# A change to a kernel

A Trainium2 kernel in Tile for eight cores. Each change is traced through the code before it is run; then its result is given, and at the end why.

## The inputs

From the reference program:

~~~python
D_MODEL = 1024
BATCH = 1
SEQ = 512
DEPTH = 1
CHUNK = 64
Q_BLOCK = 128
FOX_HEADS = 8
FOX_HEAD_DIM = 64
FOX_WIDTH = FOX_HEADS * FOX_HEAD_DIM
MLSTM_HEADS = 4
MLSTM_INNER = D_MODEL
MLSTM_V_DIM = MLSTM_INNER // MLSTM_HEADS
MLSTM_QK_DIM = MLSTM_V_DIM // 2
CONV_WIDTH = 4
D_FF = -(-(8 * D_MODEL) // (3 * 256)) * 256
FOX_FORGET_BIAS = 3.0
MLSTM_FORGET_BIAS = 3.0
LN_EPS = 1e-5
IN_SPLITS = (FOX_WIDTH, FOX_WIDTH, FOX_WIDTH, FOX_HEADS,
             MLSTM_INNER, MLSTM_INNER, MLSTM_HEADS, MLSTM_HEADS, MLSTM_INNER,
             D_MODEL, D_MODEL)
D_IN = sum(IN_SPLITS)
kernel_name = "hybrid_fox_mlstm_adaln_deepnorm_block"
_first_inputs = setup_float32
_narrow_inputs = setup_float32
~~~

The reference program's inputs, by name, type and shape, before any split over the cores:

~~~text
x: bfloat16 [1, 512, 1024]
c: bfloat16 [1, 1024]
w_ada: bfloat16 [1, 1024, 6144]
b_ada: bfloat16 [1, 6144]
w_in: bfloat16 [1, 1024, 6672]
b_in: bfloat16 [1, 6672]
conv_w: bfloat16 [1, 4, 1024]
conv_b: bfloat16 [1, 1024]
w_mq: bfloat16 [1, 4, 256, 128]
w_mk: bfloat16 [1, 4, 256, 128]
mh_norm_g: bfloat16 [1, 1024]
w_pa: bfloat16 [1, 512, 1024]
w_pb: bfloat16 [1, 1024, 1024]
w_out: bfloat16 [1, 1024, 1024]
ln1_g: bfloat16 [1, 1024]
ln1_b: bfloat16 [1, 1024]
w_ffn_in: bfloat16 [1, 1024, 5632]
w_ffn_down: bfloat16 [1, 2816, 1024]
ln2_g: bfloat16 [1, 1024]
ln2_b: bfloat16 [1, 1024]
~~~

## The kernel

This version passes the check below. Parts that the changes do not touch are left out, as marked.

~~~python
from concourse import mybir
import concourse.bass as bass
from concourse.libnrt import PhysicalAddress, get_dma_mask_from_physical, logical_to_physical_core_id
from concourse.kernels.custom_comms.operand import DstId, remote_transfer
BF = mybir.dt.bfloat16
F32 = mybir.dt.float32
AF = mybir.ActivationFunctionType
OP = mybir.AluOpType
AX = mybir.AxisListType
ET = mybir.EngineType
G = [list(range(8))]
ALPHA = 2.0 ** 0.25
EPS = 1e-5
C_FQ, C_FK, C_FV, C_FF = 0, 512, 1024, 1536
C_MU, C_MV, C_MI, C_MF, C_MO = 1544, 2568, 3592, 3596, 3600
C_GA, C_GB = 4624, 5648
def input_shard_spec():
    a = ("core_a", "core_b", "hbm")
    h = ("core_a", "core_b")
    return {
# ... lines 21 to 28 stand in the diff
        "w_pa": (None, None, a),
        "w_ffn_down": (None, a, None),
    }
def kernel(tc, ins, outs):
    nc = tc.nc
    SP, ACT, DVE, PE, PL = nc.sync, nc.scalar, nc.vector, nc.tensor, nc.gpsimd
    ds = bass.ds
    with tc.sbuf_pool(name="sb", bufs=1) as p, tc.psum_pool(name="ps", bufs=1) as pp:
        def T(name, shape, dt=BF, tag=None):
            return p.tile(shape, dt, name=name, tag=tag or name)
        def B(name, dt=F32):
            return pp.tile([128, 512], dt, name=name, tag="b", bufs=8)
        def after(inst, on):
# ... lines 42 to 54 stand in the diff
        oall = T("oall", [128, 2, 8, 256])
# ... lines 56 to 64 stand in the diff
                i = names.index(nm)
# ... lines 66 to 94 stand in the diff
            PL.memset(ident[:], 0.0)
            PL.affine_select(out=ident[:], in_=ident[:], compare_op=OP.not_equal, fill=1.0, base=0,
                             pattern=[[-1, 128]], channel_multiplier=1)
            identf = T("identf", [128, 128], F32)
            PL.memset(identf[:], 0.0)
            PL.affine_select(out=identf[:], in_=identf[:], compare_op=OP.not_equal, fill=1.0, base=0,
# ... lines 101 to 103 left out
            PL.memset(wn[:, :, 192:194], 0.0)
            warm = T("warm", [1, 1], F32)
            DVE.memset(warm[:], 0.0)
            nhalf = T("nhalf", [128, 4], F32)
            DVE.memset(nhalf[:], -0.5)
            onesf = T("onesf", [128, 128], F32)
            DVE.memset(onesf[:], 1.0)
            zeros = T("zeros", [128, 512])
# ... lines 112 to 119 stand in the diff
            DVE.memset(self_[:], 0.0)
            rows = T("rows", [40, 128])
            DVE.memset(rows[:], 0.0)
# ... lines 123 to 145 stand in the diff
                for i, src in enumerate(srcs):
                    DVE.bn_stats(st[:, 6 * i:6 * i + 6], src)
                DVE.tensor_copy(st[0:64, w:2 * w], st[64:128, 0:w])
                DVE.tensor_copy(st[64:128, w:2 * w], st[0:64, 0:w])
                mv = T("mv" + nm, [128, 2], F32)
# ... lines 151 to 159 stand in the diff
            ACT.activation(sc_th[:], cT[:], AF.Tanh, scale=0.5)
            cs1 = T("cs1", [128, 1], F32)
# ... lines 162 to 169 stand in the diff
                for j in range(n):
                    PE.matmul(ps[:, j:j + 1], lhsT=wada[:, 128 * (lo + j):128 * (lo + j + 1)], rhs=cs[:],
                              start=True, stop=True)
                part = T(f"modp{lo}", [128, n], F32)
                ACT.copy(part[:], ps[:, 0:n])
                return part
            def mod_sum(lo, n, allp):
                mod = T(f"mod{lo}", [128, n], F32)
                DVE.tensor_reduce(mod[:], allp[:].rearrange("p r f -> p f r"), axis=AX.X, op=OP.add)
                DVE.tensor_tensor(out=mod[:], in0=mod[:], in1=badaT[:, lo:lo + n], op=OP.add)
                return mod
            def norm_gather(src, mv, rs, nm, names2, mid=None):
# ... lines 182 to 187 left out
                for i, (lo, hi) in enumerate(((0, 128), (128, 512))):
                    ps = B("psT" + nm, BF)
                    for j in range(lo, hi, 128):
                        PE.transpose(ps[:, j - lo:j - lo + 128], n_[:, j:j + 128], ident[:])
                    last = (ACT.copy if i else DVE.tensor_copy)(nT[:, lo:hi], ps[:, 0:hi - lo])
                    if i == 0 and mid:
                        mid()
                    waits.append(exch(names2[i], nT[:, lo:hi], **AG))
                return waits, last
            psb = B("psbada")
            PE.matmul(psb[:, 0:48], lhsT=bada[:], rhs=ident[0:48, 0:48], start=True, stop=True)
            ACT.copy(badaT[:], psb[:, 0:48])
# ... lines 200 to 205 stand in the diff
            w_h[1]()
            tri = T("tri", [128, 128])
            PL.memset(tri[:], 1.0)
            PL.affine_select(out=tri[:], in_=tri[:], compare_op=OP.is_ge, fill=0.0, base=0,
                             pattern=[[1, 128]], channel_multiplier=-1)
            maskneg = T("maskneg", [128, 128])
            PL.memset(maskneg[:], 0.0)
            PL.affine_select(out=maskneg[:], in_=maskneg[:], compare_op=OP.is_ge, fill=-1e30, base=0,
                             pattern=[[-1, 128]], channel_multiplier=1)
            qaug = T("qaug", [128, 512])
            PL.memset(qaug[64:128, :], 1.0)
            wqk = oall[:, 0, :, 0:128]
# ... lines 218 to 332 stand in the diff
                      start=True, stop=False, skip_group_check=True)
            for q in range(2):
                for s_ in (1, 2, 3):
                    PE.matmul(nF[:, :, s_:4], lhsT=ones[:, 0:128], rhs=nh[:, q, :, 0:4 - s_], start=False,
# ... lines 337 to 349 stand in the diff
            DVE.tensor_copy(nFs[:], psC[:, 4:8])
            psr = B("psrow")
# ... lines 352 to 408 stand in the diff
                ps = psS[i] = B("psS")
                w = 128 * (i + 1)
                PE.matmul(ps[:, w - 128:w], lhsT=ident[:], rhs=maskneg[:], start=True, stop=False, skip_group_check=True)
                PE.matmul(ps[:, 0:w], lhsT=qaug[:, 128 * i:w], rhs=kaug[:, 0:w], start=False, stop=True,
                          skip_group_check=True)
            nm = T("nm", [128, 4], F32)
            sm = T("sm", [128, 4], F32)
            rc = T("rc", [128, 4], F32)
            def fox_max(i):
                DVE.tensor_reduce(nm[:, i:i + 1], psS[i][:, 0:128 * (i + 1)], axis=AX.X, op=OP.max, negate=True)
# ... lines 419 to 425 left out
            def nat_mm(t):
                psns[t] = B(f"psnat{t}")
                PE.matmul(psns[t][:, 0:NW], lhsT=ones[:, 0:128], rhs=brn[:, 0:NW], start=True, stop=False)
                for k in range(8):
                    PE.matmul(psns[t][:, 0:NW], lhsT=hT[:, k, 128 * t:128 * t + 128], rhs=wn[:, k, :],
                              start=False, stop=k == 7)
            W = [T(f"W{j}", [128, 512 - 128 * j]) for j in range(4)]
            psST = [None] * 4
            def st_mm(j):
                w = 512 - 128 * j
                ps = B("psST")
                PE.matmul(ps[:, 0:w], lhsT=mkT[:, 128 * j:128 * j + 128], rhs=mqT[:, 128 * j:512], start=True, stop=True)
# ... lines 438 to 448 stand in the diff
            fox_exp(3)
            nat_mm(1)
            fox_S(2)
            ACT.copy(nat[:, 1, :], psns[1][:, 0:194])
            fox_max(2)
            fox_exp(2)
            nat_mm(2)
            fox_S(1)
            ACT.copy(nat[:, 2, :], psns[2][:, 0:194])
# ... lines 458 to 461 left out
            ACT.copy(nat[:, 3, :], psns[3][:, 0:194])
            fox_max(0)
            DVE.tensor_reduce(ecol[:], mdg[:], axis=AX.X, op=OP.add)
            DVE.tensor_tensor(out=ecol[:], in0=nFs[:], in1=ecol[:], op=OP.subtract)
# ... lines 466 to 469 left out
            psN, psD = B("psN"), B("psD")
            for i in range(4):
                for j in range(i + 1):
# ... lines 473 to 485 stand in the diff
                w = 512 - 128 * j
                for i in range(j, 4):
                    PE.transpose(ps[:, 128 * (i - j):128 * (i - j) + 128], P[i][:, 128 * j:128 * j + 128], ident[:])
                (ACT.copy if j % 2 == 0 else DVE.tensor_copy)(PT[j][:], ps[:, 0:w])
            rden = T("rden", [128, 4], F32)
            rd2 = T("rd2", [128, 4], F32)
            DVE.scalar_tensor_tensor(out=rden[:], in0=psD[:, 0:4], scalar=-1.0, in1=ecol[:], op0=OP.mult, op1=OP.max)
            DVE.tensor_tensor(out=rden[:], in0=psD[:, 0:4], in1=rden[:], op=OP.max)
            for i in (1, 0):
# ... lines 495 to 500 stand in the diff
                for k in range(8):
                    PE.matmul(psmo[:, 128 * t:128 * t + 128], lhsT=hT[:, k, 128 * t:128 * t + 128], rhs=wmo[:, k, :],
                              start=False, stop=k == 7)
            mth = T("mth", [128, 512])
            ACT.activation(mth[:], psmo[:], AF.Tanh, scale=0.5)
            w_hs()
            hb = T("hb", [128, 2], F32)
            DVE.tensor_scalar(out=hb[:], in0=bcol[:, 2:4], scalar1=0.5, scalar2=None, op0=OP.mult)
            ghalf = T("ghalf", [128, 128])
            DVE.tensor_scalar(out=ghalf[:], in0=mhg[:], scalar1=0.5, scalar2=None, op0=OP.mult)
            gth = [T("gth0", [128, 512]), T("gth1", [128, 512])]
            def gate_mm(gi, wg):
                ps = B("psg")
                for k in range(8):
                    PE.matmul(ps[:], lhsT=wg[:, k, :], rhs=hT[:, k, :], start=k == 0, stop=k == 7)
                ACT.activation(gth[gi][:], ps[:], AF.Tanh, scale=0.5, bias=hb[:, gi:gi + 1])
            gs = T("gs", [128, 4, 128])
            def gs_op(t):
                DVE.scalar_tensor_tensor(out=gs[:, t, :], in0=mth[:, 128 * t:128 * t + 128], scalar=1.0, in1=ghalf[:],
# ... lines 520 to 525 stand in the diff
                    PE.matmul(psO[0:64, 128 * i:128 * i + 128], lhsT=nat[:, j, 128:192],
# ... lines 527 to 569 stand in the diff
            for b_ in range(4):
                PE.matmul(psya[:], lhsT=wpa[:, b_, :], rhs=atta[:, b_, :], start=b_ == 0, stop=b_ == 3)
# ... lines 572 to 577 stand in the diff
            wo = T("wo", [128, 8, 1024])
            wov = ins["w_out"][0].rearrange("(k p) f -> p k f", p=128)
            def halves(name, src):
                t_ = T(name, [128, 512])
                for hh in range(2):
                    SP.dma_start(out=t_[64 * hh:64 * hh + 64, :],
                                 in_=src[0:1, 512 * hh:512 * hh + 512].broadcast_to([64, 512]))
                return t_
            for q in range(4):
                d_ = SP.dma_start(out=wo[:, 2 * q:2 * q + 2, :], in_=wov[:, 2 * q:2 * q + 2, :])
                if q == 0:
                    after(d_, n_ready)
                if q == 2:
                    after(d_, hm_ready)
            l1g = halves("l1g", ins["ln1_g"])
            l1b = halves("l1b", ins["ln1_b"])
            SP.dma_start(out=wada[:, 3072:6144], in_=ins["w_ada"][0][:, 3072:6144])
            wf = T("wf", [128, 8, 704])
            wfv = ins["w_ffn_in"][0].rearrange("(k p) f -> p k f", p=128)
            SP.dma_start(out=wf[:, :, 0:352], in_=wfv[:, :, ds(pid * 352, 352)])
            SP.dma_start(out=wf[:, :, 352:704], in_=wfv[:, :, ds(pid * 352 + 2816, 352)])
            wd = T("wd", [128, 3, 1024], tag="D")
# ... lines 600 to 618 stand in the diff
                    for k in range(4):
                        PE.matmul(ps[:, 128 * k:128 * k + 128],
                                  lhsT=gcol[:, 4 * q + k:4 * q + k + 1].to_broadcast([128, 128]), rhs=ident[:],
                                  start=True, stop=True)
                    ACT.copy(out[:, 512 * q:512 * q + 512], ps[:])
            for hf in range(2):
                for r in range(4):
                    for k in range(8):
                        rr = 4 * hf + r
                        PE.matmul(psy[hf][:, 64 * r:64 * r + 64], lhsT=wpb[:, k, 128 * rr:128 * rr + 128],
                                  rhs=hma[:, k, :], start=k == 0, stop=k == 7)
# ... lines 630 to 677 left out
            warmup(13)
            pso = [B("pso0"), B("pso1")]
            for q in range(2):
                for a_ in range(2):
                    PE.matmul(pso[q][:, 0:256], lhsT=al[:, a_, :], rhs=x1[:, 256 * q:256 * q + 256], start=a_ == 0,
# ... lines 683 to 688 stand in the diff
            l2g = halves("l2g", ins["ln2_g"])
            l2b = halves("l2b", ins["ln2_b"])
            DVE.tensor_scalar(out=badaT[:, 32:40], in0=badaT[:, 32:40], scalar1=1.0, scalar2=None, op0=OP.add)
            mod3 = mod_sum(24, 24, moda3)
            g2h = T("g2h", [128, 8])
            DVE.tensor_copy(g2h[:], mod3[:, 16:24])
            g2bc = T("g2bc", [128, 1024])
            bcast_row(g2h, g2bc)
# ... lines 697 to 703 stand in the diff
                i_ = h2A[0][:, :, 0, h, :] if j == 0 else h2A[1][:, :, j - 1, h, :]
                DVE.tensor_scalar(out=hT2[:, k, :].rearrange("p (t r q) -> p r t q", t=4, r=8),
                                  in0=i_.rearrange("p r (t q) -> p r t q", t=4),
                                  scalar1=mod3[:, 8 + k:9 + k], scalar2=mod3[:, k:k + 1], op0=OP.mult, op1=OP.add)
# ... lines 708 to 711 left out
            for k in range(3):
                m = MS[k][1]
                DVE.tensor_tensor(out=wd[0:m, k, :], in0=wd[0:m, k, :], in1=g2bc[0:m, :], op=OP.mult)
# ... lines 715 to 733 left out
            def down_mm(ps, c, tp, ks):
                for k in ks:
                    for t in (2 * tp, 2 * tp + 1):
                        m = MS[k][1]
                        PE.matmul(ps[:, 256 * (t % 2):256 * (t % 2) + 256], lhsT=hid[0:m, k, 128 * t:128 * t + 128],
                                  rhs=wd[0:m, k, 256 * c:256 * c + 256], start=k == 0 and t % 2 == 0, stop=k == 2,
                                  skip_group_check=True)
            CS = ((0, 0), (1, 0), (0, 1), (1, 1))
            for c, (hf, q) in enumerate(CS):
# ... lines 743 to 747 left out
                for tp in range(2):
                    down_mm(pss[tp], cw, tp, (2,) if c == 0 else (0, 1, 2))
                    (ACT.copy if tp else DVE.tensor_copy)(part[:, c, 2 * tp:2 * tp + 2, :].rearrange("p t f -> p (t f)"),
                                                          pss[tp][:])
                r_waits.append(exch(f"r{c}", part[:, c], rearrange="R (S q) t f -> S (R q) t f", sizes={"S": 8}))
            for w_ in r_waits:
                w_()
            for c, (hf, q) in enumerate(CS):
                for t in range(4):
                    PE.matmul(pso[q][64 * hf:64 * hf + 64, 0:256], lhsT=rsel[:, 64 * t:64 * t + 64], rhs=recv[:, c, t, :],
# ... lines 758 to 775 stand in the diff
                (SP if hf else ACT).dma_start(out=ov[:, :, 512 * hf + 256 * i:512 * hf + 256 * i + 256],
                                              in_=oall[64 * hf:64 * hf + 64, i])
~~~

## The check

Each version is built for the chip and then run in the instruction-level simulator with its race detector on. The run must end, and the outputs must be finite and agree with the reference within bounds. A version can fail by a data race, a semaphore race, a deadlock, NaN or inf, wrong values, a read of memory that it has not written, or a refusal by the build. The simulator fills memory that was never written with NaN and refuses most reads of bytes that still belong to an earlier tile. Tile gives a tile its slot at its first write; tiles of one tag take their slots in the order in which the code first writes them, while other ready work may be reordered; a deadlock over slots is found when the kernel is built.

## Change 1, to the kernel above

~~~diff
--- before.py
+++ after.py
@@ -21,8 +21,8 @@
         "x": (None, a, None),
         "c": (None, a),
         "w_ada": (None, a, None),
-        "conv_w": (None, None, h),
-        "conv_b": (None, h),
+        "conv_w": (None, None, a),
+        "conv_b": (None, a),
         "w_mq": (None, h, None, None),
         "w_mk": (None, h, None, None),
         "mh_norm_g": (None, a),
@@ -42,13 +42,14 @@
             tc.add_manual_dep(inst.ins, on.ins.name,
                               mybir.DependencyInfo(mybir.DependencyClass.Sync, mybir.DependencyReason.DATA),
                               reason="load behind an exchange")
+        ux = T("ux", [128, 512])
         moda1 = T("moda1", [128, 8, 16], F32)
         moda2 = T("moda2", [128, 8, 8], F32)
         moda3 = T("moda3", [128, 8, 24], F32)
         hA = [T(f"hA{i}", [128, 8, n, 2, 64]) for i, n in ((0, 1), (1, 3))]
         gA = [T(f"gA{i}", [128, 8, 64]) for i in range(2)]
         atta = T("atta", [128, 4, 512])
-        hsa = T("hsa", [128, 8, 8], F32)
+        hsa = T("hsa", [128, 2, 24], F32)
         hma = T("hma", [128, 8, 64])
         h2A = [T(f"h2A{i}", [128, 8, n, 2, 64]) for i, n in ((0, 1), (1, 3))]
         recv = T("recv", [128, 4, 4, 256])
@@ -56,9 +57,9 @@
         def fl(t):
             return t[:].rearrange("p r j h t -> p r (j h t)")
         rdst = [recv[:, c] for c in range(4)]
-        names = ["moda1", "h0", "h1", "ga", "gb", "att", "hs", "hm", "moda2", "moda3", "h20", "h21", "r0", "r1", "r2", "r3", "o0", "o1"]
-        dests = [moda1[:], fl(hA[0]), fl(hA[1]), gA[0][:], gA[1][:], atta[:], hsa[:], hma[:], moda2[:], moda3[:],
-                 fl(h2A[0]), fl(h2A[1])] + rdst + [oall[:, 0], oall[:, 1]]
+        names = ["moda1", "h0", "h1", "ga", "gb", "att", "hs", "hm", "moda2", "moda3", "h20", "h21", "r0", "r1", "r2", "r3", "o0", "o1", "u"]
+        dests = [moda1[:], fl(hA[0]), fl(hA[1]), gA[0][:], gA[1][:], atta[:], hsa[:, 1], hma[:], moda2[:], moda3[:],
+                 fl(h2A[0]), fl(h2A[1])] + rdst + [oall[:, 0], oall[:, 1], ux[:]]
         with tc.collective(replica_groups=G, shared_outs=dests, sems=len(dests)) as cc, \
                 tc.manual_schedule(engines={ET.PE, ET.Activation, ET.DVE, ET.SP, ET.Pool}):
             def exch(nm, src, **kw):
@@ -66,29 +67,41 @@
                 d = dests[i]
                 inc = cc.remote_dma_broadcast_einops(d, src, remote_sem=cc.sems[i], **kw)
                 return lambda: cc.wait_inc(cc.sems[i], inc, acquire=[d])
+            def pair_send(nm, src):
+                i = names.index(nm)
+                for arm in tc.SwitchCoreId([ET.Pool]):
+                    phys = logical_to_physical_core_id(arm.logical ^ 1, arm.node_id_4, trn_type="TRN2")
+                    mask = get_dma_mask_from_physical(arm.pa.phys, phys)
+                    assert mask == 0xFFFF
+                    cc.remote_dma_fused([remote_transfer(
+                        dst_ids=[DstId(rid=arm.pa.rid, pnc=PhysicalAddress.from_phys(phys).pnc)],
+                        dma_engine_mask=mask, remote_sem=cc.sems[i].sem, src=src, dst=dests[i])])
+                return lambda: cc.wait_inc(cc.sems[i], 16, acquire=[dests[i]])
             AG = dict(repeat="R p f -> S p R f")
             TOK = dict(rearrange="R p (S t) -> S p R t", sizes={"S": 8})
             xo = T("xo", [128, 512])
             SP.dma_start(out=xo[0:64, :], in_=ins["x"][0][:, 0:512])
             ACT.dma_start(out=xo[64:128, :], in_=ins["x"][0][:, 512:1024])
             cT = T("cT", [128, 1])
-            SP.dma_start(out=cT[:], in_=ins["c"][0].rearrange("(p o) -> p o", o=1))
+            ACT.dma_start(out=cT[:], in_=ins["c"][0].rearrange("(p o) -> p o", o=1))
+            pid = SP.partition_id()
+            hd = pid // 2
             wada = T("wada", [128, 6144])
             SP.dma_start(out=wada[:, 0:2048], in_=ins["w_ada"][0][:, 0:2048])
+            win = ins["w_in"][0].rearrange("(k p) f -> p k f", p=128)
+            wmu = T("wmu", [128, 8, 128], tag="D")
+            SP.dma_start(out=wmu[:], in_=win[:, :, ds(pid * 128 + C_MU, 128)])
             bada = T("bada", [48, 128])
             SP.dma_start(out=bada[:], in_=ins["b_ada"][0].rearrange("(j p) -> j p", p=128))
             brow = T("brow", [1, 6672], tag="C")
             SP.dma_start(out=brow[:], in_=ins["b_in"][:, :])
-            win = ins["w_in"][0].rearrange("(k p) f -> p k f", p=128)
             wg16 = T("wg16", [128, 8, 16])
             SP.dma_start(out=wg16[:, :, 0:8], in_=win[:, :, C_FF:C_FF + 8])
             SP.dma_start(out=wg16[:, :, 8:16], in_=win[:, :, C_MI:C_MI + 8])
-            pid = SP.partition_id()
-            hd = pid // 2
-            wmu = T("wmu", [128, 8, 256], tag="D")
-            SP.dma_start(out=wmu[:], in_=win[:, :, ds(hd * 256 + C_MU, 256)])
-            cwr = T("cwr", [8, 128])
-            cbr = T("cbr", [1, 256])
+            cwr = T("cwr", [4, 128])
+            SP.dma_start(out=cwr[:], in_=ins["conv_w"][0])
+            cbr = T("cbr", [1, 128])
+            SP.dma_start(out=cbr[:], in_=ins["conv_b"][:, :])
             ones = T("ones", [128, 512])
             DVE.memset(ones[:], 1.0)
             ident = T("ident", [128, 128])
@@ -112,8 +125,8 @@
             DVE.memset(zeros[:], 0.0)
             epsc = T("epsc", [128, 1], F32)
             DVE.memset(epsc[:], EPS)
-            mu = T("mu", [128, 2, 516])
-            DVE.memset(mu[:, :, 0:3], 0.0)
+            mu = T("mu", [128, 516])
+            DVE.memset(mu[:, 0:3], 0.0)
             gpad = T("gpad", [128, 8], F32)
             DVE.memset(gpad[:], 0.0)
             self_ = T("self", [40, 4, 128])
@@ -123,23 +136,25 @@
             brn = T("brn", [128, 338])
             DVE.memset(brn[:], 0.0)
             DVE.memset(brn[0:1, 192:193], 1.0)
-            hcb = T("hcb", [128, 256])
+            hcb = T("hcb", [128, 128])
             DVE.memset(hcb[:], 0.0)
             vpid = DVE.partition_id()
             vhd = vpid // 2
-            def warmup(n, w=512):
-                ps = B("pswarm")
+            psw = B("pswarm")
+            def warmup(n, ps=None):
+                ps = ps or B("pswarm")
                 for _ in range(n):
-                    PE.matmul(ps[:, 0:w], lhsT=ones[:, 0:128], rhs=ones[:, 0:w], start=True, stop=True)
-            warmup(9)
-            DVE.tensor_copy(self_[:, :, 64], ident[0:40, 0:4])
-            DVE.tensor_copy(self_[:, :, 96], ident[0:40, 32:36])
+                    PE.matmul(ps[:], lhsT=ones[:, 0:128], rhs=ones[:], start=True, stop=True)
+            warmup(9, psw)
             rsel = T("rsel", [128, 320])
             rq = T("rq", [128, 16], F32)
             sela = T("sela", [40, 4, 128])
             selc = T("selc", [40, 4])
-            DVE.tensor_tensor(out=selc[:], in0=ident[0:40, 4:8], in1=ident[0:40, 36:40], op=OP.add)
-            DVE.tensor_copy(sela[:], selc[:].unsqueeze(2).to_broadcast([40, 4, 128]))
+            def sel_ops():
+                DVE.tensor_copy(self_[:, :, 64], ident[0:40, 0:4])
+                DVE.tensor_copy(self_[:, :, 96], ident[0:40, 32:36])
+                DVE.tensor_tensor(out=selc[:], in0=ident[0:40, 4:8], in1=ident[0:40, 36:40], op=OP.add)
+                DVE.tensor_copy(sela[:], selc[:].unsqueeze(2).to_broadcast([40, 4, 128]))
             def ln_stats(srcs, nm):
                 w = 6 * len(srcs)
                 st = T("st" + nm, [128, 2 * w], F32)
@@ -151,9 +166,9 @@
                 DVE.bn_aggr(mv[:], st[:])
                 return mv
             mvx = ln_stats([xo[:]], "x")
+            rsx = T("rsx", [128, 1], F32)
             vex = T("vex", [128, 1], F32)
             DVE.tensor_scalar(out=vex[:], in0=mvx[:, 1:2], scalar1=EPS, scalar2=None, op0=OP.add)
-            rsx = T("rsx", [128, 1], F32)
             PL.tensor_tensor(out=rsx[:], in0=vex[:], in1=nhalf[:, 0:1], op=OP.pow)
             ACT.activation(warm[:], warm[:], AF.Tanh)
             sc_th = T("sc_th", [128, 1], F32)
@@ -162,8 +177,6 @@
             ACT.activation(cs1[:], sc_th[:], AF.Copy, scale=0.5, bias=0.5)
             cs = T("cs", [128, 1])
             ACT.activation(cs[:], cT[:], AF.Copy, scale=cs1[:])
-            ACT.dma_start(out=cwr[:], in_=ins["conv_w"][0].rearrange("j (m p) -> (j m) p", p=128))
-            ACT.dma_start(out=cbr[:], in_=ins["conv_b"][:, :])
             badaT = T("badaT", [128, 48], F32)
             def mod_mm(lo, n):
                 ps = B("psm")
@@ -200,6 +213,8 @@
             part1 = mod_mm(0, 16)
             w_mod1 = exch("moda1", part1[:], **AG)
             w_h, h_ready = norm_gather(xo, mvx, rsx, "h", ("h0", "h1"))
+            sel_ops()
+            warmup(3, psw)
             ACT.activation(warm[:], warm[:], AF.Softplus)
             w_mod1()
             w_h[0]()
@@ -218,115 +233,90 @@
             after(SP.dma_start(out=wqk[:, :, 0:64], in_=win[:, :, ds(pid * 64 + C_FQ, 64)]), h_ready)
             SP.dma_start(out=wqk[:, :, 64:128], in_=win[:, :, ds(pid * 64 + C_FK, 64)])
             wmq = T("wmq", [128, 2, 128])
-            SP.dma_start(out=wmq[:], in_=ins["w_mq"][0, 0].rearrange("(k p) f -> p k f", p=128))
             wmk = T("wmk", [128, 2, 128])
-            SP.dma_start(out=wmk[:], in_=ins["w_mk"][0, 0].rearrange("(k p) f -> p k f", p=128))
+            own, other = (pid % 2) * 128, ((pid + 1) % 2) * 128
+            for w_, nm in ((wmk, "w_mk"), (wmq, "w_mq")):
+                SP.dma_start(out=w_[:, 0, :], in_=ins[nm][0, 0][ds(own, 128), :])
+                SP.dma_start(out=w_[:, 1, :], in_=ins[nm][0, 0][ds(other, 128), :])
             SP.dma_start(out=wn[:, :, 0:128], in_=win[:, :, ds(pid * 128 + C_MV, 128)])
             SP.dma_start(out=wn[:, :, 128:192], in_=win[:, :, ds(pid * 64 + C_FV, 64)])
             wmo = oall[:, 0, :, 128:256]
             SP.dma_start(out=wmo[:], in_=win[:, :, ds(pid * 128 + C_MO, 128)])
-            SP.dma_start(out=wada[:, 2048:3072], in_=ins["w_ada"][0][:, 2048:3072])
-            wga = oall[:, 1, :, 0:128]
-            SP.dma_start(out=wga[:], in_=win[:, :, ds(pid * 128 + C_GA, 128)])
-            wgb = oall[:, 1, :, 128:256]
-            SP.dma_start(out=wgb[:], in_=win[:, :, ds(pid * 128 + C_GB, 128)])
-            mhg = T("mhg", [128, 128])
-            SP.dma_start(out=mhg[:], in_=ins["mh_norm_g"][0:1, :].broadcast_to([128, 128]))
-            wpa = T("wpa", [128, 4, 128])
-            for r in range(8):
-                SP.dma_start(out=wpa[16 * r:16 * r + 16, :, :],
-                             in_=ins["w_pa"][0][64 * r:64 * r + 64, :].rearrange("(b a) f -> a b f", a=16))
-            wpb = T("wpb", [128, 8, 1024])
-            wpv = ins["w_pb"][0].rearrange("(k p) f -> p k f", p=128)
-            d_wpb = [SP.dma_start(out=wpb[:, 2 * q:2 * q + 2, :], in_=wpv[:, 2 * q:2 * q + 2, :]) for q in range(4)]
             def rsel_ops():
                 DVE.memset(rsel[:], 0.0)
                 DVE.tensor_reduce(rq[:], ident[:].rearrange("p (r q) -> p q r", q=16), axis=AX.X, op=OP.add)
                 DVE.tensor_copy(rsel[:].rearrange("p (t z) -> p t z", z=80)[:, :, 0:16],
                                 rq[:].unsqueeze(1).to_broadcast([128, 4, 16]))
             ppid = PE.partition_id()
-            phd = ppid // 2
             psc = B("psbias")
             def bcolmm(col, off, n=128):
                 PE.matmul(psc[0:n, col:col + 1], lhsT=brow[0:1, ds(off, n)], rhs=ones[0:1, 0:1], start=True, stop=True)
-            warmup(4)
-            bcolmm(0, phd * 256 + C_MU)
-            bcolmm(1, phd * 256 + (C_MU + 128))
+            bcolmm(1, ppid * 128 + C_MU)
             bcolmm(2, ppid * 128 + C_GA)
             bcolmm(3, ppid * 128 + C_GB)
             bcolmm(12, ppid * 64 + C_FQ, 64)
             bcolmm(13, ppid * 64 + C_FK, 64)
-            PE.matmul(psc[:, 4:12], lhsT=cwr[:], rhs=ident[0:8, 0:8], start=True, stop=True)
-            warmup(2)
+            PE.matmul(psc[:, 4:8], lhsT=cwr[:], rhs=ident[0:4, 0:4], start=True, stop=True)
+            warmup(4, psw)
             DVE.tensor_scalar(out=badaT[:, 8:16], in0=badaT[:, 8:16], scalar1=1.0, scalar2=None, op0=OP.add)
             DVE.tensor_copy(brn[0:1, 194:202], brow[:, C_FF:C_FF + 8])
             DVE.tensor_copy(brn[0:1, 202:210], brow[:, C_MI:C_MI + 8])
-            DVE.tensor_copy(brn[0:1, 0:128], brow[:, ds(vpid * 128 + C_MV, 128)])
-            DVE.tensor_copy(brn[0:1, 128:192], brow[:, ds(vpid * 64 + C_FV, 64)])
-            DVE.tensor_copy(brn[0:1, 210:338], brow[:, ds(vpid * 128 + C_MO, 128)])
             DVE.tensor_scalar(out=hcb[0:1, :], in0=cbr[:], scalar1=0.5, scalar2=None, op0=OP.mult)
             mod1 = mod_sum(0, 16, moda1)
-            bcol = T("bcol", [128, 12], F32)
+            bcol = T("bcol", [128, 8], F32)
             bq = T("bq", [128, 1], F32)
             bk = T("bk", [128, 1], F32)
-            def bias_ops():
-                DVE.tensor_copy(bcol[:], psc[:, 0:12])
-                DVE.tensor_scalar(out=bq[0:64, :], in0=psc[0:64, 12:13], scalar1=0.125, scalar2=None, op0=OP.mult)
-                DVE.tensor_copy(bk[64:128, :], psc[0:64, 13:14])
             hT = T("hT", [128, 8, 512], tag="hT")
+            KO = (0, 4, 1, 2, 5, 3, 7, 6)
             def modulate(k):
                 o_ = hT[:, k, :].rearrange("p (r t) -> p r t", r=8)
                 j, h = k % 4, k // 4
                 i_ = hA[0][:, :, 0, h, :] if j == 0 else hA[1][:, :, j - 1, h, :]
-                if k in (4, 6):
+                if k in (4, 5, 6):
                     ACT.activation(o_, i_, AF.Identity, scale=mod1[:, 8 + k:9 + k], bias=mod1[:, k:k + 1])
                 else:
                     DVE.tensor_scalar(out=o_, in0=i_, scalar1=mod1[:, 8 + k:9 + k], scalar2=mod1[:, k:k + 1],
                                       op0=OP.mult, op1=OP.add)
-            for k in (0, 4):
+            cdiag = T("cdiag", [128, 4, 128])
+            modulate(0)
+            modulate(4)
+            DVE.tensor_copy(bcol[:, 1:8], psc[:, 1:8])
+            DVE.tensor_scalar(out=bq[0:64, :], in0=psc[0:64, 12:13], scalar1=0.125, scalar2=None, op0=OP.mult)
+            DVE.tensor_copy(bk[64:128, :], psc[0:64, 13:14])
+            for j in range(4):
+                DVE.tensor_scalar(out=cdiag[:, j, :], in0=ident[:], scalar1=bcol[:, 4 + j:5 + j], scalar2=0.5,
+                                  op0=OP.mult, op1=OP.mult)
+            for k in KO[2:]:
                 modulate(k)
-            bias_ops()
-            cdiag = T("cdiag", [128, 8, 128])
-            def cdiag_op(j, m):
-                DVE.tensor_scalar(out=cdiag[:, 2 * j + m, :], in0=ident[:], scalar1=bcol[:, 4 + 2 * j + m:5 + 2 * j + m],
-                                  scalar2=0.5, op0=OP.mult, op1=OP.mult)
-            cdiag_op(0, 0)
-            cdiag_op(1, 0)
-            cdiag_op(2, 0)
-            cdiag_op(3, 0)
-            for k in (1, 5, 2, 6, 3, 7):
-                modulate(k)
-            psmu = [B("psmu0"), B("psmu1")]
-            def mu_mm(m, kh):
-                for k in ((0, 4) if kh == 0 else (1, 5, 2, 6, 3, 7)):
-                    PE.matmul(psmu[m][:], lhsT=wmu[:, k, 128 * m:128 * m + 128], rhs=hT[:, k, :],
-                              start=k == 0, stop=k == 7)
-            mu_mm(0, 0)
-            mu_mm(1, 0)
-            mu_mm(0, 1)
-            psg = B("psg16")
+            psmu, psg = B("psmu"), B("psg16")
             for t in range(4):
-                PE.matmul(psg[:, 16 * t:16 * t + 16], lhsT=ones[:, 0:128], rhs=brn[:, 194:210], start=True, stop=False)
-                for k in range(8):
+                PE.matmul(psg[:, 16 * t:16 * t + 16], lhsT=ones[:, 0:128], rhs=brn[:, 194:210], start=t == 0, stop=False,
+                          skip_group_check=True)
+            for i, k in enumerate(KO):
+                PE.matmul(psmu[:], lhsT=wmu[:, k, :], rhs=hT[:, k, :], start=i == 0, stop=i == 7)
+                for t in range(4):
                     PE.matmul(psg[:, 16 * t:16 * t + 16], lhsT=hT[:, k, 128 * t:128 * t + 128], rhs=wg16[:, k, :],
-                              start=False, stop=k == 7)
-            mu_mm(1, 1)
+                              start=False, stop=i == 7, skip_group_check=True)
             g16 = T("g16", [128, 4, 16], F32)
             DVE.tensor_copy(g16[:].rearrange("p t g -> p (t g)"), psg[:, 0:64])
             gsel = T("gsel", [128, 2, 4], F32)
             DVE.tensor_copy(gsel[:, 0, :].unsqueeze(2), g16[:, :, ds(vpid, 1)])
             DVE.tensor_copy(gsel[:, 1, :].unsqueeze(2), g16[:, :, ds(vhd + 12, 1)])
             nls = T("nls", [128, 2, 4], F32)
+            ACT.activation(mu[:, 3:515], psmu[:], AF.Identity, bias=bcol[:, 1:2])
             ACT.activation(nls[:], gsel[:], AF.Softplus, scale=-1.0)
             ACT.activation(warm[:], warm[:], AF.Exp)
             DVE.tensor_copy(gpad[:, 4:8].unsqueeze(2), g16[:, :, ds(vhd + 8, 1)])
-            DVE.tensor_scalar(out=mu[:, 0, 3:515], in0=psmu[0][:], scalar1=bcol[:, 0:1], scalar2=None, op0=OP.add)
             nh = T("nh", [128, 2, 2, 4])
             DVE.tensor_copy(nh[:, 0], nls[:])
             DVE.tensor_tensor(out=nh[:, 1], in0=nls[:], in1=nh[:, 0], op=OP.subtract)
-            ACT.activation(mu[:, 1, 3:515], psmu[1][:], AF.Identity, bias=bcol[:, 1:2])
-            for j in range(4):
-                cdiag_op(j, 1)
+            uo = T("uo", [128, 512])
+            pscv = B("pscv")
+            PE.matmul(pscv[:], lhsT=hcb[:], rhs=ones[:], start=True, stop=False)
+            def conv_mm(j):
+                PE.matmul(pscv[:], lhsT=cdiag[:, j, :], rhs=mu[:, j:j + 512], start=False, stop=j == 3)
+            conv_mm(0)
+            conv_mm(1)
             psC = B("psC")
             nF = psC[:, 0:8].rearrange("p (g t) -> p g t", g=2)
             PE.matmul(psC[:, 0:8], lhsT=tri[:], rhs=nh[:, 0].rearrange("p g t -> p (g t)"),
@@ -337,13 +327,8 @@
                               stop=False, skip_group_check=True)
             PE.matmul(psC[:, 0:8], lhsT=tri[:], rhs=nh[:, 1].rearrange("p g t -> p (g t)"),
                       start=False, stop=True, skip_group_check=True)
-            u = T("u", [128, 2, 512])
-            pscv = [B("pscv0"), B("pscv1")]
-            def conv_mm(m):
-                PE.matmul(pscv[m][:], lhsT=hcb[:, 128 * m:128 * m + 128], rhs=ones[:], start=True, stop=False)
-                for j in range(4):
-                    PE.matmul(pscv[m][:], lhsT=cdiag[:, 2 * j + m, :], rhs=mu[:, m, j:j + 512], start=False, stop=j == 3)
-            conv_mm(0)
+            conv_mm(2)
+            conv_mm(3)
             aF = T("aF", [128, 8], F32)
             DVE.tensor_tensor(out=aF[:], in0=psC[:, 0:8], in1=gpad[:], op=OP.add)
             nFs = T("nFs", [128, 4], F32)
@@ -352,57 +337,74 @@
             PE.transpose(psr[0:8, 0:128], aF[:], identf[:])
             DVE.tensor_copy(rows[0:8, :], psr[0:8, 0:128])
             DVE.tensor_tensor(out=rows[32:40, :], in0=psr[0:8, 0:128], in1=rows[0:8, :], op=OP.subtract)
-            conv_mm(1)
+            th = T("cth0", [128, 512])
+            ACT.activation(th[:], pscv[:], AF.Tanh)
+            u_ready = DVE.scalar_tensor_tensor(out=uo[:], in0=th[:], scalar=1.0, in1=pscv[:], op0=OP.add, op1=OP.mult)
+            w_u = pair_send("u", uo[:])
+            psqk = B("psqk")
+            def qk_mm(k):
+                PE.matmul(psqk[:], lhsT=wqk[:, k, :], rhs=hT[:, k, :], start=k == 0, stop=k == 7)
+            for k in range(2):
+                qk_mm(k)
             psA = B("psA")
             for i in range(4):
                 PE.matmul(psA[:, 128 * i:128 * i + 128], lhsT=sela[:, i, :], rhs=rows[:], start=True, stop=True)
             psF = B("psF")
             for i in range(4):
                 PE.matmul(psF[:, 128 * i:128 * i + 128], lhsT=self_[:, i, :], rhs=rows[:], start=True, stop=True)
-            th = [T("cth0", [128, 512]), T("cth1", [128, 512])]
+            for k in range(2, 8):
+                qk_mm(k)
             Mb = T("Mb", [128, 512], F32, tag="taff")
             kaug = T("kaug", [128, 512])
-            ACT.activation(th[0][:], pscv[0][:], AF.Tanh)
-            DVE.scalar_tensor_tensor(out=u[:, 0, :], in0=th[0][:], scalar=1.0, in1=pscv[0][:], op0=OP.add, op1=OP.mult)
-            ACT.activation(th[1][:], pscv[1][:], AF.Tanh)
-            DVE.scalar_tensor_tensor(out=u[:, 1, :], in0=th[1][:], scalar=1.0, in1=pscv[1][:], op0=OP.add, op1=OP.mult)
+            ACT.copy(kaug[64:128, :], psF[64:128, :])
             DVE.tensor_tensor_scan(Mb[:], psA[:], zeros[:], 0.0, OP.max, OP.max)
-            ACT.copy(kaug[64:128, :], psF[64:128, :])
-            mqT = T("mqT", [128, 512])
-            mkT = T("mkT", [128, 512])
-            psmq, psmk = B("psmq"), B("psmk")
-            psqk = B("psqk")
-            part2 = mod_mm(16, 8)
-            w_m2 = exch("moda2", part2[:], **AG)
-            def mqk_mm(m):
-                PE.matmul(psmk[:], lhsT=wmk[:, m, :], rhs=u[:, m, :], start=m == 0, stop=m == 1)
-                PE.matmul(psmq[:], lhsT=wmq[:, m, :], rhs=u[:, m, :], start=m == 0, stop=m == 1)
-            w_m2()
-            def qk_mm(k):
-                PE.matmul(psqk[:], lhsT=wqk[:, k, :], rhs=hT[:, k, :], start=k == 0, stop=k == 7)
-            for k in range(4):
-                qk_mm(k)
-            mqk_mm(0)
-            mqk_mm(1)
-            for k in range(4, 8):
-                qk_mm(k)
+            after(SP.dma_start(out=wada[:, 2048:3072], in_=ins["w_ada"][0][:, 2048:3072]), u_ready)
+            wga = oall[:, 1, :, 0:128]
+            SP.dma_start(out=wga[:], in_=win[:, :, ds(pid * 128 + C_GA, 128)])
+            wgb = oall[:, 1, :, 128:256]
+            SP.dma_start(out=wgb[:], in_=win[:, :, ds(pid * 128 + C_GB, 128)])
+            mhg = T("mhg", [128, 128])
+            SP.dma_start(out=mhg[:], in_=ins["mh_norm_g"][0:1, :].broadcast_to([128, 128]))
+            wpa = T("wpa", [128, 4, 128])
+            SP.dma_start(out=wpa[:], in_=ins["w_pa"][0].rearrange("(p b) f -> p b f", b=4))
+            wpb = T("wpb", [128, 8, 1024])
+            wpv = ins["w_pb"][0].rearrange("(k p) f -> p k f", p=128)
+            def wpb_load(q):
+                return SP.dma_start(out=wpb[:, 2 * q:2 * q + 2, :], in_=wpv[:, 2 * q:2 * q + 2, :])
+            wpb_load(0)
+            wpb_load(1)
             ecol = T("ecol", [128, 4], F32)
             E = [T(f"E{j}", [128, 512 - 128 * j]) for j in range(4)]
             def e_op(j):
                 ACT.activation(E[j][:], Mb[:, 128 * j:512], AF.Exp, scale=-1.0, bias=aF[:, 4 + j:5 + j])
                 PL.affine_select(out=E[j][:, 0:128], in_=E[j][:, 0:128], compare_op=OP.is_ge, fill=0.0, base=0,
                                  pattern=[[1, 128]], channel_multiplier=-1)
-            ACT.activation(mqT[:], psmq[:], AF.Copy, scale=128.0 ** -0.5)
-            DVE.tensor_copy(mkT[:], psmk[:])
+            mqT = T("mqT", [128, 512])
+            mkT = T("mkT", [128, 512])
+            psmk, psmq = B("psmk"), B("psmq")
+            def mqk_mm(m, u_):
+                PE.matmul(psmk[:], lhsT=wmk[:, m, :], rhs=u_[:], start=m == 0, stop=m == 1)
+                PE.matmul(psmq[:], lhsT=wmq[:, m, :], rhs=u_[:], start=m == 0, stop=m == 1)
+            mqk_mm(0, uo)
+            w_u()
             e_op(0)
             ACT.activation(qaug[0:64, :], psqk[0:64, :], AF.Identity, scale=0.125, bias=bq[0:64, :])
+            DVE.tensor_copy(brn[0:1, 0:128], brow[:, ds(vpid * 128 + C_MV, 128)])
+            DVE.tensor_copy(brn[0:1, 128:192], brow[:, ds(vpid * 64 + C_FV, 64)])
+            DVE.tensor_copy(brn[0:1, 210:338], brow[:, ds(vpid * 128 + C_MO, 128)])
             DVE.tensor_scalar(out=kaug[0:64, :], in0=psqk[64:128, :], scalar1=bk[64:128, :], scalar2=None, op0=OP.add)
+            mqk_mm(1, ux)
+            DVE.tensor_copy(mkT[:], psmk[:])
+            ACT.activation(mqT[:], psmq[:], AF.Copy, scale=128.0 ** -0.5)
             e_op(1)
             e_op(2)
             e_op(3)
             mdg = T("mdg", [128, 4, 128], F32)
             PL.tensor_tensor(out=mdg[:], in0=Mb[:].rearrange("p (i t) -> p i t", i=4),
                              in1=identf[:].unsqueeze(1).to_broadcast([128, 4, 128]), op=OP.mult)
+            part2 = mod_mm(16, 8)
+            w_m2 = exch("moda2", part2[:], **AG)
+            w_m2()
             P = [T(f"P{i}", [128, 128 * (i + 1)]) for i in range(4)]
             psS = [None] * 4
             def fox_S(i):
@@ -438,11 +440,11 @@
                 psST[j] = ps
             def w_op(j):
                 DVE.tensor_tensor(out=W[j][:], in0=psST[j][:, 0:512 - 128 * j], in1=E[j][:], op=OP.mult)
+            nat_mm(0)
             for j in range(4):
                 st_mm(j)
             for j in range(4):
                 w_op(j)
-            nat_mm(0)
             fox_S(3)
             ACT.copy(nat[:, 0, :], psns[0][:, 0:194])
             fox_max(3)
@@ -473,13 +475,11 @@
                     wj = W[j][:, 128 * (i - j):128 * (i - j) + 128]
                     PE.matmul(psN[:, 128 * i:128 * i + 128], lhsT=wj, rhs=nat[:, j, 0:128], start=j == 0, stop=j == i)
                     PE.matmul(psD[:, i:i + 1], lhsT=wj, rhs=nat[:, j, 192:193], start=j == 0, stop=j == i)
-            hst = T("hst", [128, 4, 6], F32)
-            hmv = T("hmv", [128, 4, 2], F32)
             for i in range(4):
-                DVE.bn_stats(hst[:, i, :], psN[:, 128 * i:128 * i + 128])
-            for i in range(4):
-                n_ready = DVE.bn_aggr(hmv[:, i, :], hst[:, i, :])
-            w_hs = exch("hs", hmv[:].rearrange("p a b -> p (a b)"), **AG)
+                n_ready = DVE.bn_stats(hsa[:, 0, 6 * i:6 * i + 6], psN[:, 128 * i:128 * i + 128])
+            w_hs = pair_send("hs", hsa[:, 0])
+            after(wpb_load(2), n_ready)
+            wpb_load(3)
             PT = [T(f"PT{j}", [128, 512 - 128 * j]) for j in range(4)]
             def pt_op(j):
                 ps = B("psPT", BF)
@@ -495,6 +495,9 @@
                 fox_norm(i)
             DVE.reciprocal(rden[:], rden[:])
             DVE.tensor_tensor(out=rd2[:], in0=rden[:], in1=rden[:], op=OP.mult)
+            mod2 = mod_sum(16, 8, moda2)
+            g1h = T("g1h", [128, 8])
+            DVE.tensor_scalar(out=g1h[:], in0=mod2[:], scalar1=0.5, scalar2=None, op0=OP.mult)
             psmo = B("psmo")
             for t in range(4):
                 PE.matmul(psmo[:, 128 * t:128 * t + 128], lhsT=ones[:, 0:128], rhs=brn[:, 210:338], start=True, stop=False)
@@ -520,6 +523,24 @@
                                          op0=OP.add, op1=OP.mult)
             for j in (3, 2, 1, 0):
                 pt_op(j)
+            g1bc = T("g1bc", [128, 512], F32)
+            xa = T("xa", [128, 512], F32)
+            psgb = B("psgb")
+            for hf in range(2):
+                for k in range(4):
+                    PE.matmul(psgb[64 * hf:64 * hf + 64, 128 * k:128 * k + 128],
+                              lhsT=g1h[:, 4 * hf + k:4 * hf + k + 1].to_broadcast([128, 64]), rhs=ident[:],
+                              start=True, stop=True)
+            ACT.copy(g1bc[:], psgb[:])
+            gate_mm(0, wga)
+            hmv = T("hmv", [128, 4, 2], F32)
+            for i in range(4):
+                DVE.bn_aggr(hmv[:, i, :], hsa[:, :, 6 * i:6 * i + 6])
+            hvar = T("hvar", [128, 4], F32)
+            DVE.tensor_tensor(out=hvar[:], in0=hmv[:, :, 1], in1=rd2[:], op=OP.mult)
+            hrs = T("hrs", [128, 4], F32)
+            DVE.tensor_scalar(out=hvar[:], in0=hvar[:], scalar1=EPS, scalar2=None, op0=OP.add)
+            PL.tensor_tensor(out=hrs[:], in0=hvar[:], in1=nhalf[:], op=OP.pow)
             psO = B("psO")
             for i in range(4):
                 for j in range(i + 1):
@@ -527,43 +548,25 @@
                               rhs=PT[j][:, 128 * (i - j):128 * (i - j) + 128], start=j == 0, stop=j == i)
             attT = T("attT", [64, 512])
             att_ready = ACT.copy(attT[:], psO[0:64, :])
-            w_att = exch("att", attT[:], repeat="R (b a) f -> S (R a) b f", sizes={"a": 16})
-            hp = hsa[:, ds(vhd * 2, 2), :].rearrange("p r (a b) -> p r a b", b=2)
-            h4 = T("h4", [128, 2, 4, 2], F32)
-            DVE.tensor_copy(h4[:], hp)
-            hs2 = T("hs2", [128, 4, 2], F32)
-            DVE.tensor_tensor(out=hs2[:], in0=h4[:, 0], in1=h4[:, 1], op=OP.add)
-            hdf = T("hdf", [128, 4], F32)
-            DVE.tensor_tensor(out=hdf[:], in0=h4[:, 0, :, 0], in1=h4[:, 1, :, 0], op=OP.subtract)
-            hmean = T("hmean", [128, 4], F32)
-            DVE.tensor_scalar(out=hmean[:], in0=hs2[:, :, 0], scalar1=0.5, scalar2=None, op0=OP.mult)
-            DVE.scalar_tensor_tensor(out=hdf[:], in0=hdf[:], scalar=0.25, in1=hdf[:], op0=OP.mult, op1=OP.mult)
-            hvar = T("hvar", [128, 4], F32)
-            DVE.scalar_tensor_tensor(out=hvar[:], in0=hs2[:, :, 1], scalar=0.5, in1=hdf[:], op0=OP.mult, op1=OP.add)
-            DVE.tensor_tensor(out=hvar[:], in0=hvar[:], in1=rd2[:], op=OP.mult)
-            hve = T("hve", [128, 4], F32)
-            DVE.tensor_scalar(out=hve[:], in0=hvar[:], scalar1=EPS, scalar2=None, op0=OP.add)
-            hrs = T("hrs", [128, 4], F32)
-            PL.tensor_tensor(out=hrs[:], in0=hve[:], in1=nhalf[:], op=OP.pow)
+            w_att = exch("att", attT[:], repeat="R (a b) f -> S (R a) b f", sizes={"a": 16})
             hn = T("hn", [128, 4, 128])
             hmT = T("hmT", [128, 512])
             for t in range(4):
                 gs_op(t)
             for t in range(4):
-                DVE.scalar_tensor_tensor(out=hn[:, t, :], in0=psN[:, 128 * t:128 * t + 128], scalar=hmean[:, t:t + 1],
+                DVE.scalar_tensor_tensor(out=hn[:, t, :], in0=psN[:, 128 * t:128 * t + 128], scalar=hmv[:, t, 0:1],
                                          in1=gs[:, t, :], op0=OP.subtract, op1=OP.mult)
-            gate_mm(1, wgb)
             hfac = T("hfac", [128, 4], F32)
             DVE.tensor_tensor(out=hfac[:], in0=hrs[:], in1=rden[:], op=OP.mult)
-            psh = B("psh", BF)
+            psh = [B("psh0", BF), B("psh1", BF)]
             for t in range(4):
                 DVE.tensor_scalar(out=hn[:, t, :], in0=hn[:, t, :], scalar1=hfac[:, t:t + 1], scalar2=None, op0=OP.mult)
-                PE.transpose(psh[:, 128 * t:128 * t + 128], hn[:, t, :], ident[:])
-            DVE.tensor_copy(hmT[:, 0:256], psh[:, 0:256])
-            hm_ready = ACT.copy(hmT[:, 256:512], psh[:, 256:512])
+                PE.transpose(psh[t // 2][:, 128 * (t % 2):128 * (t % 2) + 128], hn[:, t, :], ident[:])
+            ACT.copy(hmT[:, 0:256], psh[0][:, 0:256])
+            hm_ready = DVE.tensor_copy(hmT[:, 256:512], psh[1][:, 0:256])
             w_hm = exch("hm", hmT[:], **TOK)
             w_att()
-            gate_mm(0, wga)
+            gate_mm(1, wgb)
             w_gb = exch("gb", gth[1][:], **TOK)
             ACT.activation(warm[:], epsc[0:1, :], AF.Sqrt)
             psya = B("psya")
@@ -572,6 +575,7 @@
             yaf = T("yaf", [128, 512])
             DVE.scalar_tensor_tensor(out=yaf[:], in0=gth[0][:], scalar=1.0, in1=psya[:], op0=OP.add, op1=OP.mult)
             w_ga = exch("ga", yaf[:], **TOK)
+            DVE.tensor_scalar(out=xa[:], in0=xo[:], scalar1=ALPHA, scalar2=None, op0=OP.mult)
             w_hm()
             w_gb()
             w_ga()
@@ -600,19 +604,6 @@
             psy = [B("psyb0"), B("psyb1")]
             yb = T("yb", [128, 512])
             y = T("y", [128, 8, 64])
-            mod2 = mod_sum(16, 8, moda2)
-            g1h = T("g1h", [128, 8])
-            DVE.tensor_scalar(out=g1h[:], in0=mod2[:], scalar1=0.5, scalar2=None, op0=OP.mult)
-            g1bc = T("g1bc", [128, 512], F32)
-            psgb = B("psgb")
-            for hf in range(2):
-                for k in range(4):
-                    PE.matmul(psgb[64 * hf:64 * hf + 64, 128 * k:128 * k + 128],
-                              lhsT=g1h[:, 4 * hf + k:4 * hf + k + 1].to_broadcast([128, 64]), rhs=ident[:],
-                              start=True, stop=True)
-            ACT.copy(g1bc[:], psgb[:])
-            xa = T("xa", [128, 512], F32)
-            DVE.tensor_scalar(out=xa[:], in0=xo[:], scalar1=ALPHA, scalar2=None, op0=OP.mult)
             def bcast_row(gcol, out):
                 for q in range(2):
                     ps = B("psgb")
@@ -683,6 +674,7 @@
                               stop=False, skip_group_check=True)
             warmup(4)
             w_h2, h2_ready = norm_gather(x1, mv1, rs1, "h2", ("h20", "h21"))
+            warmup(4)
             after(SP.dma_start(out=wd[:, 0:2, :],
                                in_=ins["w_ffn_down"][0][0:256, :].rearrange("(k p) f -> p k f", p=128)), h2_ready)
             SP.dma_start(out=wd[0:96, 2, :], in_=ins["w_ffn_down"][0][256:352, :])
@@ -697,7 +689,6 @@
             ACT.activation(warm[:], warm[:], AF.Silu)
             w_h2[0]()
             w_h2[1]()
-            warmup(3)
             hT2 = T("hT2", [128, 8, 512], tag="hT")
             def modulate2(k):
                 j, h = k % 4, k // 4
@@ -758,18 +749,19 @@
                               start=False, stop=t == 3, skip_group_check=True)
             ob = T("ob", [128, 2, 256])
             ln_affine([pso[0][:, 0:256], pso[1][:, 0:256]], l2g, l2b, "z2", [ob[:, 0], ob[:, 1]])
-            for i in range(2):
-                osem = cc.sems[names.index(f"o{i}")]
-                for arm in tc.SwitchCoreId([ET.Pool]):
-                    base = arm.logical - arm.logical % 8
-                    phys = [logical_to_physical_core_id(base + r, arm.node_id_4, trn_type="TRN2") for r in range(8)]
+            osem = [cc.sems[names.index(f"o{i}")] for i in range(2)]
+            for arm in tc.SwitchCoreId([ET.Pool]):
+                base = arm.logical - arm.logical % 8
+                phys = [logical_to_physical_core_id(base + r, arm.node_id_4, trn_type="TRN2") for r in range(8)]
+                for i in range(2):
                     cc.remote_dma_fused([remote_transfer(
                         dst_ids=[DstId(rid=arm.pa.rid, pnc=PhysicalAddress.from_phys(phys[0]).pnc)],
                         dma_engine_mask=get_dma_mask_from_physical(arm.pa.phys, phys[0]),
-                        remote_sem=osem.sem, src=ob[:, i], dst=oall[:, i, arm.logical % 8, :])])
-                    if arm.logical % 8 == 0:
-                        inc = sum(bin(get_dma_mask_from_physical(ph, phys[0])).count("1") for ph in phys)
-                        cc.wait_inc(osem, inc, acquire=[oall[:, i]])
+                        remote_sem=osem[i].sem, src=ob[:, i], dst=oall[:, i, arm.logical % 8, :])])
+                if arm.logical % 8 == 0:
+                    inc = sum(bin(get_dma_mask_from_physical(ph, phys[0])).count("1") for ph in phys)
+                    for i in range(2):
+                        cc.wait_inc(osem[i], inc, acquire=[oall[:, i]])
         ov = outs[0][0].rearrange("(r t) f -> t r f", r=8)
         for i in range(2):
             for hf in range(2):
~~~

### Trace

1. Hunks in order.
- conv_w and conv_b are sharded eight ways.
- New tile `ux`. `hsa` becomes [128,2,24]. `names` and `dests` gain "u", and "hs" lands in `hsa[:, 1]`.
- `pair_send` is added.
- Loads are reordered. `wmu` becomes [128,8,128] (tag D), `cwr` [4,128], `cbr` [1,128].
- `mu`, `hcb`, `cdiag` and `bcol` shrink. `psw` is a long-lived warm-up bank. `sel_ops` moves later.
- `wmq`/`wmk` load by own and other half. Other loads move behind `u_ready`.
- `psc` columns change, `KO` order is used, and `psg` is interleaved with `psmu`.
- The convolution has one channel half. `uo` is sent, `qk_mm` moves, the `brn` fills move, and part2 moves.
- `nat_mm(0)` goes before `st_mm`. The hs statistics become a pair exchange. mod2, g1h and g1bc move earlier, and the gates swap.
- The att layout changes, `psh` splits in two, and the o sends share one switch.

2. Names against destinations. `names` counts 12 + 4 + 2 + 1 = 19. `dests` counts 12 + 4 + 2 + 1 = 19, with "hs" at index 6 facing `hsa[:, 1]` and "u" last facing `ux[:]`. The indices agree, and `sems=len(dests)` follows.

3. Does the semaphore count of a pair send match? The wait is `cc.wait_inc(cc.sems[i], 16, ...)`, and `assert mask == 0xFFFF` makes the engine mask 16 bits. The o send counts popcount of the mask per sender, so one sender gives 16. Each core is the partner of exactly one other (`arm.logical ^ 1`), and each of "u" and "hs" is sent once. No other increment can meet that wait.

4. Does the half-split of the mLSTM input give the same numbers? Core `pid` holds input columns `pid * 128 + C_MU`, which are rows `(pid % 2) * 128` of head `pid // 2`. `wmk[:, 0]` loads `ds(own, 128)` and multiplies `uo`; `wmk[:, 1]` loads `ds(other, 128)` and multiplies `ux`. For pid 5: own 128, other 0, and partner 4 sends rows 0..127 of head 2. The conv shard of 128 channels matches the same `pid`. The sum is complete for both halves.

5. Convolution operands. `mu` is written at 0:3 and 3:515. Reads `mu[:, j:j + 512]` end at 515 for j=3, so column 515 is never touched. `cdiag` uses `bcol[:, 4 + j:5 + j]`, j=0..3, columns 4..7. `psc[:, 4:8]` comes from `cwr` [4,128] against `ident[0:4, 0:4]`. `bcol[:, 1:8]` reads `psc` 1..7, all written on 128 partitions; column 0 is neither written nor copied. Printed reads of `bcol` are 1:2, 2:4 and 4..7, so no NaN enters.

6. Does the interleaved `psg` group lose sums? Only t=0 carries `start=t == 0`. It clears the bank's bits and sets columns 0..15. For t=1..3 the bits are clear, so those matmuls overwrite columns 16..63. The eight rounds of k all add. The Trainium skill allows precisely this: `first_mm` on the first matmul only, with groups on disjoint columns. `psmu` starts in its own bank, so its start clears nothing of `psg`. `KO` names each of 0..7 once.

7. Moved `brn` fills. `psg` reads columns 194:210, filled before. Columns 0:192 and 210:338 are filled on DVE after the scan, and first read by `nat_mm(0)` and `psmo`, both later. `brow` lives longer in tag C; the other tile of that tag is not printed, so its timing cannot be traced.

8. Can PSUM slots close a cycle? Early on, `psw`, `psbada`, `psm`, two `psT` and `psc` make six at most, and `psw` ends at `warmup(4, psw)`, before `psmu`. In the middle `pscv`, `psC`, `psr`, `psqk`, `psA`, `psF`, `psmk`, `psmq` are eight names, but `pscv`, `psC` and `psr` are released by DVE and ACT work that needs only earlier PE work. `psm` for part2 then needs a free bank: `psA` is released by the scan, `psF` by `ACT.copy(kaug[64:128, :]...)`. With `nat_mm(0)` first, `psns[0]`, four `psST` and `psS[3]` make six. Later `psN`, `psmo`, `psgb`, `psg`, `psO`, `psh0`, `psh1` make seven even with nothing released. No wait for a slot depends on a later PE instruction.

9. Engine order around the exchange. ACT: `mu`, softplus, `th`, `kaug`, `e_op(0)`, `qaug`, `mqT`. DVE: `aF`, `nFs`, `rows`, `uo`, scan, `brn`, `kaug`, `mkT`. PE: conv, `psr`, two `qk_mm`, `psA`, `psF`, the rest of `qk_mm`, `mqk_mm(0, uo)`, then `ux`. `uo` needs nothing of the u exchange itself, so each partner sends before it waits for `ux`. SP holds the w_ada load behind `u_ready`; the loads `uo` needs precede it in the queue. part2 needs that load, and nothing before `u_ready` needs part2.

10. The hs exchange. DVE writes `hsa[:, 0]`, 6 values per i, 24 in all; the partner writes `hsa[:, 1]`. `w_hs()` stands after `mth`, and `bn_aggr(hmv[:, i, :], hsa[:, :, 6 * i:6 * i + 6])` comes later still. Each half has 128 columns, so aggregating 12 values gives mean and variance over 256, replacing the hand merge. `hmv[:, t, 0:1]` serves as fp32 pointer scalar. Is the [128,2,6] strided input accepted, where `ln_stats` passed a flat row? The Trainium skill does not say; this stays a small open risk of refusal.

11. Removed waits and moved reads. mod2 reads `moda2` after `w_m2()`, still called earlier. `g1h`, `g1bc` and `xa` are now written before their old place, so later readers find them. `phd`, `u` and `d_wpb` disappear; no printed line uses them.

12. att layout. Source partition 4a+b of core R goes to `atta[16R + a, b]`, that is row 64R+4a+b. `wpa` by `(p b)` with p=16R+a holds row 4p+b, the same. The send steps source partitions by 4 along a; the DMA page warns when a later dimension steps partitions, but the previous form also split partitions into two factors, and how the einops call cuts them into transfers is not printed. This stays a second open risk.

13. `psh0`/`psh1`. Each takes two bf16 transposes of 128 columns, even counts on aligned words. ACT reads one bank and DVE the other, so no collision. The o sends precede both waits in each arm, with counts unchanged.

14. SBUF shrinks: `mu`, `u`, `cdiag`, `hcb` and `wmu` give back more than `ux` and `uo` add, while tag D keeps the size of `wd`.

15. Weighing. No certain fault was found. The riskiest new access is the PE read of `ux`, written by the partner; `w_u()` before `mqk_mm(1, ux)` closes it. Open points are the 3-D `bn_aggr` input, the att partition split and the unseen tag C tile. A pass is the expected outcome.

Verdict before the run: it passes the check (chance of passing: 76 in 100).

### Result

The version passed the check.

## Why change 1 passed

A near version read memory that it had not written, or went out of bounds:

~~~text
concourse.bass_interp.WorkerFailure: Worker process crashed during simulation: 2 (exit code 1), 4 (exit code 1), 5 (exit code 1), 6 (exit code 1), 7 (exit code 1), 8 (exit code 1)
Worker 2 raised RuntimeError: Attempt to read data for psum tensor psbias_284 (id: 6) accessed memory that's partially uninitialized
(The other workers' errors are in this exception's `raised`, and on stderr.)
~~~

From that version to this one:

~~~diff
--- before.py
+++ after.py
@@ -252,5 +252,5 @@
             def bcolmm(col, off, n=128):
                 PE.matmul(psc[0:n, col:col + 1], lhsT=brow[0:1, ds(off, n)], rhs=ones[0:1, 0:1], start=True, stop=True)
-            bcolmm(0, ppid * 128 + C_MU)
+            bcolmm(1, ppid * 128 + C_MU)
             bcolmm(2, ppid * 128 + C_GA)
             bcolmm(3, ppid * 128 + C_GB)
@@ -281,5 +281,5 @@
             modulate(0)
             modulate(4)
-            DVE.tensor_copy(bcol[:], psc[:, 0:8])
+            DVE.tensor_copy(bcol[:, 1:8], psc[:, 1:8])
             DVE.tensor_scalar(out=bq[0:64, :], in0=psc[0:64, 12:13], scalar1=0.125, scalar2=None, op0=OP.mult)
             DVE.tensor_copy(bk[64:128, :], psc[0:64, 13:14])
@@ -304,5 +304,5 @@
             DVE.tensor_copy(gsel[:, 1, :].unsqueeze(2), g16[:, :, ds(vhd + 12, 1)])
             nls = T("nls", [128, 2, 4], F32)
-            ACT.activation(mu[:, 3:515], psmu[:], AF.Identity, bias=bcol[:, 0:1])
+            ACT.activation(mu[:, 3:515], psmu[:], AF.Identity, bias=bcol[:, 1:2])
             ACT.activation(nls[:], gsel[:], AF.Softplus, scale=-1.0)
             ACT.activation(warm[:], warm[:], AF.Exp)
~~~

The place nearest to breaking was the bias bank `psc`. The old kernel filled columns 0 and 1 from two `bcolmm` calls; with one channel half only one call remains, so one of columns 0..7 has no writer.

Here `bcolmm(1, ppid * 128 + C_MU)`, `bcolmm(2, ...)`, `bcolmm(3, ...)` and the `psc[:, 4:8]` matmul write columns 1..7 on all 128 partitions. `DVE.tensor_copy(bcol[:, 1:8], psc[:, 1:8])` reads exactly those. The printed readers of `bcol` take `1:2`, `2:4` and columns 4..7, so the unwritten column 0 is never read.

The near version wrote columns 0 and 2..7 but copied `psc[:, 0:8]`. Column 1 had no writer, and the message names `psbias` as "partially uninitialized". The message does not name the reader; the lines that differ point to this copy.

The deciding rule, that a version can fail by a read of memory that it has not written, comes from the stated check and the message. On a chip the near version would likely only copy stale data that no printed line uses (not run).

The trace in hindsight. The forecast was right. Step 5 decided it: columns 1..7 written, column 0 neither copied nor read.

Step 8 is false in "make seven even with nothing released". Its list omits `psD`, four `psPT` tiles and the second `psg`: thirteen before `psya`, against eight slots, so releases are needed.

Step 14 is false in counting `wmu` among what "give back": tag D stays at 6144 bytes for `wd`. The saving stands without it: `mu` 1032, `u` 2048, `cdiag` 1024 and `hcb` 256 make 4360 bytes, against 2048 added by `ux` and `uo`.

The pass settles, for build and simulator, the doubts on `bn_aggr`'s three-dimensional input (step 10), the att split (step 12) and tag C (step 7). Steps 7 and 12 rested on unprinted lines.

To carry over. When a change halves the columns written into a shared PSUM tile, list which columns still have a writer and compare them with the exact range of the bulk copy that evacuates the tile.
